# Two-layer encoder with attention, convolution, spatial gating and gated feed-forward

A Trainium2 kernel in Tile, and a series of changes to it. Each change is traced through the code, then its result is given.

The kernel keeps the transposed activations `x` in SBUF for both layers and streams the projection weights through the `raw` and `split` pools, where ScalarE and VectorE cut each half chunk into a high and a low part. Every projection runs three TensorE matmuls per 128-row block into a `ps` bank, and for those that read `xs` VectorE or ScalarE applies the row norm afterwards through `rc`, `bc` or `bc2`. Attention, a 31-tap convolution and a spatial gating branch fill the `hm` tiles, which the output projection reads before the feed-forward part reuses them in three groups. The convolution is issued with lowered priority so that VectorE runs it beside the projections. The framework inserts the waits between engines from each tile's reads and writes, and a tag's slot passes on only after every access to its earlier tile.

## The kernel

This version passes the check below.

~~~python
import math
from contextlib import ExitStack
import numpy as np
import concourse.bass as bass
import concourse.tile as tile
from concourse import mybir
from concourse._compat import with_exitstack
F32 = mybir.dt.float32
F32R = mybir.dt.float32r
AF = mybir.ActivationFunctionType
ALU = mybir.AluOpType
AX = mybir.AxisListType
PSUM = bass.MemoryType.PSUM
P = 128
D = 2048
S = 256
DEPTH = 2
KT = D // P
NQ, NKV = 8, 2
FF = 5632
FT = FF // P
TAPS = 31
HALO = TAPS // 2
EPS = 1e-6
NEG = -3.0e38
SCALE = 1.0 / math.sqrt(128.0)
CH = 2048
HC = CH // 2
OFF_Q, OFF_K, OFF_V, OFF_CA, OFF_CG, OFF_U, OFF_VS = 0, 1024, 1280, 1536, 2048, 2560, 3072
MIX_FIRST = [0, 1, 2, 3, 4, 5, 6, 7, 12, 13, 14, 15]
MIX_CONV = [8, 9, 10, 11]
N_EARLY = 8
CONV_LATER = 1200
OUT_REST = [(late, m) for i in range(8) for late, m in ((0, 8 + i), (1, i))]
THIRDS = [(0, 16), (16, 16), (32, 12)]
C_G1, C_G2, C_GF = 0, 32, 64
C_L = 80
L_W, L_B, L_CG, L_CB, L_SINK, L_N = 0, 124, 128, 132, 136, 144
C_N = C_L + DEPTH * L_N
T_ID, T_MASK, T_COS, T_SIN, T_N = 0, 128, 640, 896, 1152
class Weights:
    AHEAD = 3
    def __init__(self, nc, w, raw_pool, split_pool):
        self.nc, self.w = nc, w
        self.n = w.shape[0]
        self.raw_pool, self.split_pool = raw_pool, split_pool
        self.raw, self.parts = {}, {}
        self.loaded = self.split_done = 0
        self.cur, self.off = -1, HC
    def load(self, pieces=1):
        i = self.loaded
        if i >= self.n:
            return
        t = self.raw_pool.tile([P, CH], F32, tag="raw", name=f"raw{i}")
        for k in range(pieces):
            c = slice(k * CH // pieces, (k + 1) * CH // pieces)
            self.nc.sync.dma_start(t[:, c], self.w[i, :, c])
        self.raw[i] = t
        self.loaded += 1
    def split(self, pieces=1):
        i = self.split_done
        if i >= 2 * self.n:
            return
        r = self.raw[i // 2][:, i % 2 * HC:(i % 2 + 1) * HC]
        h = self.split_pool.tile([P, HC], F32R, tag="wh", name=f"wh{i}")
        lo = self.split_pool.tile([P, HC], F32R, tag="wl", name=f"wl{i}")
        for k in range(pieces):
            c = slice(k * HC // pieces, (k + 1) * HC // pieces)
            self.nc.scalar.copy(out=h[:, c], in_=r[:, c])
            self.nc.vector.tensor_tensor(
                out=lo[:, c], in0=r[:, c], in1=h[:, c].bitcast(F32), op=ALU.subtract
            )
        self.parts[i] = (h, lo)
        self.split_done += 1
        if i % 2 == 1:
            self.raw.pop(i // 2)
            self.load()
    def take(self, n):
        if self.off == HC:
            self.parts.pop(self.cur, None)
            self.cur += 1
            self.off = 0
            while self.split_done <= min(self.cur + self.AHEAD, 2 * self.n - 1):
                self.split()
        h, lo = self.parts[self.cur]
        c = slice(self.off, self.off + n)
        self.off += n
        return h[:, c], lo[:, c]
@with_exitstack
def encoder_kernel(
    ctx: ExitStack,
    tc: tile.TileContext,
    xT: bass.AP,
    w: bass.AP,
    cst: bass.AP,
    lrow: bass.AP,
    tab: bass.AP,
    out: bass.AP,
):
    nc = tc.nc
    consts = ctx.enter_context(tc.tile_pool(name="consts", bufs=1))
    acts = ctx.enter_context(tc.tile_pool(name="acts", bufs=1))
    raw_pool = ctx.enter_context(tc.tile_pool(name="raw", bufs=3))
    split_pool = ctx.enter_context(tc.tile_pool(name="split", bufs=4))
    tmp = ctx.enter_context(tc.tile_pool(name="tmp", bufs=2))
    ps = ctx.enter_context(tc.tile_pool(name="ps", bufs=4, space=PSUM))
    pm = ctx.enter_context(tc.tile_pool(name="pm", bufs=3, space=PSUM))
    W = Weights(nc, w, raw_pool, split_pool)
    cs = consts.tile([P, C_N], F32, name="cs")
    tb = consts.tile([P, T_N], F32, name="tb")
    ones = consts.tile([P, P], F32, name="ones")
    eps = consts.tile([P, 1], F32, name="eps")
    mhalf = consts.tile([P, 2], F32, name="mhalf")
    zero = consts.tile([P, 1], F32, name="zero")
    nc.vector.memset(ones, 1.0)
    nc.vector.memset(eps, EPS)
    nc.vector.memset(mhalf, -0.5)
    nc.vector.memset(zero, 0.0)
    ident = tb[:, T_ID:T_ID + P]
    x = [acts.tile([P, S], F32, name=f"x{k}") for k in range(KT)]
    xs = [acts.tile([P, 2 * S], F32R, name=f"xs{k}") for k in range(KT)]
    hm = [acts.tile([P, 2, 2 * S], F32R, name=f"hm{k}") for k in range(KT // 2)]
    nc.sync.dma_start(cs, cst)
    nc.sync.dma_start(x[0], xT[:, 0, :])
    nc.sync.dma_start(x[1], xT[:, 1, :])
    W.load(pieces=4)
    for k in range(2, KT):
        nc.sync.dma_start(x[k], xT[:, k, :])
        if k in (5, 11):
            W.load()
    nc.sync.dma_start(tb, tab)
    def lcol(l, c, n=1):
        o = C_L + l * L_N + c
        return cs[:, o:o + n]
    def hm_part(i, part):
        return hm[i // 2][:, i % 2, part * S:(part + 1) * S]
    def hilo(dst_hi, dst_lo, src):
        nc.scalar.copy(out=dst_hi, in_=src)
        nc.vector.tensor_tensor(
            out=dst_lo, in0=src, in1=dst_hi.bitcast(F32), op=ALU.subtract
        )
    class Sums:
        def __init__(self, name):
            self.acc = tmp.tile([P, S], F32, tag="sqacc", name=f"sqacc_{name}")
            self.n = 0
        def add(self, k):
            if self.n == 0:
                nc.scalar.activation(self.acc, x[k], AF.Square)
            else:
                q = tmp.tile([P, S], F32, tag="sq", name="sq")
                nc.scalar.activation(q, x[k], AF.Square)
                nc.vector.tensor_tensor(out=self.acc, in0=self.acc, in1=q, op=ALU.add)
            self.n += 1
    def feed(k, gcol, sums):
        g = cs[:, gcol + k:gcol + k + 1]
        nc.scalar.activation(xs[k][:, :S], x[k], AF.Copy, scale=g)
        nc.vector.scalar_tensor_tensor(
            out=xs[k][:, S:], in0=x[k], scalar=g, in1=xs[k][:, :S].bitcast(F32),
            op0=ALU.mult, op1=ALU.subtract,
        )
        sums.add(k)
    def rstd_col(sq, n, name, own=""):
        pc = pm.tile([P, 512], F32, tag="pm" + own, name=f"pc_{name}", bufs=1 if own else 3)
        for t in range(2):
            nc.tensor.matmul(
                pc[:, t:t + 1], sq[:, t * P:(t + 1) * P], ones[:, 0:1], start=True, stop=True
            )
        c0 = tmp.tile([P, 2], F32, tag="c0" + own, name=f"c0_{name}")
        nc.vector.tensor_scalar(
            out=c0, in0=pc[:, 0:2], scalar1=1.0 / n, scalar2=EPS, op0=ALU.mult, op1=ALU.add
        )
        c1 = tmp.tile([P, 2], F32, tag="c1" + own, name=f"c1_{name}", bufs=3)
        nc.gpsimd.tensor_tensor(out=c1, in0=c0, in1=mhalf, op=ALU.pow)
        dg = tmp.tile([P, 2, P], F32, tag="dg" + own, name=f"dg_{name}", bufs=1)
        for t in range(2):
            nc.vector.tensor_scalar(
                out=dg[:, t, :], in0=ident, scalar1=c1[:, t:t + 1], scalar2=None, op0=ALU.mult
            )
        return c1, dg
    def rstd_bc(dg, name, own=""):
        pb = pm.tile([P, 512], F32, tag="pm" + own, name=f"pb_{name}", bufs=1 if own else 3)
        nc.tensor.matmul(
            pb[:, :S], ones, dg.rearrange("p a b -> p (a b)"), start=True, stop=True
        )
        r = tmp.tile([P, S], F32, tag="rbc" + own, name=f"rbc_{name}", bufs=1 if own else 2)
        nc.scalar.copy(out=r, in_=pb[:, :S])
        return r
    def norm(sums, name):
        col, dg = rstd_col(sums.acc, D, name)
        return col, rstd_bc(dg, name)
    def three(acc, wh, wl, xh, xl, first, last):
        nc.tensor.matmul(acc, wh, xh, start=first, stop=False)
        nc.tensor.matmul(acc, wh, xl, start=False, stop=False)
        nc.tensor.matmul(acc, wl, xh, start=False, stop=last)
    def xs_part(k, part):
        return xs[k][:, part * S:(part + 1) * S]
    def proj(kts, part, g):
        accs = [ps.tile([P, 512], F32, tag="ps", name=f"acc{i}") for i in range(g)]
        for i, k in enumerate(kts):
            wh, wl = W.take(g * P)
            for j in range(g):
                c = slice(j * P, (j + 1) * P)
                three(accs[j][:, :S], wh[:, c], wl[:, c], part(k, 0), part(k, 1),
                      i == 0, i == len(kts) - 1)
        return accs
    def proj_tok(width, g):
        accs = [ps.tile([P, 512], F32, tag="ps", name=f"acct{i}") for i in range(2)]
        for k in range(KT):
            wh, wl = W.take(width)
            for t in range(2):
                xh = xs[k][:, t * P:(t + 1) * P]
                xl = xs[k][:, S + t * P:S + (t + 1) * P]
                a = accs[t][:, :width]
                nc.tensor.matmul(a, xh, wh, start=(k == 0), stop=False)
                nc.tensor.matmul(a, xh, wl, start=False, stop=False)
                nc.tensor.matmul(a, xl, wh, start=False, stop=(k == KT - 1))
        return accs
    SWAP = [i + 16 if i < 16 else i - 16 for i in range(32)]
    def rope(t):
        sw = tmp.tile([32, 2, S], F32, tag="sw", name="sw", bufs=1)
        nc.vector.stream_shuffle(sw, t[:32], SWAP)
        cos = tb[:32, T_COS:T_COS + S].unsqueeze(1).to_broadcast([32, 2, S])
        sin = tb[:32, T_SIN:T_SIN + S].unsqueeze(1).to_broadcast([32, 2, S])
        nc.vector.tensor_tensor(out=sw, in0=sw, in1=sin, op=ALU.mult)
        nc.vector.tensor_tensor(out=t[:32], in0=t[:32], in1=cos, op=ALU.mult)
        nc.vector.tensor_tensor(out=t[:32], in0=t[:32], in1=sw, op=ALU.add)
    def scores(l, p, t, qT, kT, sc):
        g = p // 2
        pS = pm.tile([P, 2, S], F32, tag="pm", name="pS")
        for hh in range(2):
            nc.tensor.matmul(
                pS[:, hh, :], qT[:, hh, t * P:(t + 1) * P], kT[:, g, :], start=True, stop=True
            )
        sm = tmp.tile([P, 2, S + 1], F32, tag="sm", name="sm", bufs=4)
        mask = tb[:, T_MASK + t * S:T_MASK + (t + 1) * S].unsqueeze(1).to_broadcast([P, 2, S])
        nc.vector.scalar_tensor_tensor(
            out=sm[:, :, :S], in0=pS, scalar=sc[:, t:t + 1], in1=mask, op0=ALU.mult, op1=ALU.add
        )
        nc.vector.tensor_copy(sm[:, :, S], lcol(l, L_SINK + 2 * p, 2))
        nm = tmp.tile([P, 2], F32, tag="nm", name="nm", bufs=4)
        nc.vector.tensor_reduce(out=nm, in_=sm, axis=AX.X, op=ALU.max, negate=True)
        den = tmp.tile([P, 2], F32, tag="den", name="den", bufs=4)
        for hh in range(2):
            nc.scalar.activation(
                sm[:, hh, :], sm[:, hh, :], AF.Exp, bias=nm[:, hh:hh + 1],
                accum_out=den[:, hh:hh + 1],
            )
        rd = tmp.tile([P, 2], F32, tag="rd", name="rd", bufs=4)
        nc.vector.reciprocal(rd, den)
        for hh in range(2):
            nc.scalar.activation(
                sm[:, hh, :S], sm[:, hh, :S], AF.Copy, scale=rd[:, hh:hh + 1]
            )
        return sm
    def mix_values(p, t, sm, v):
        g = p // 2
        pT = pm.tile([P, 4, P], F32, tag="pm", name="pT")
        for hh in range(2):
            for kt in range(2):
                nc.tensor.transpose(
                    pT[:, 2 * hh + kt, :], sm[:, hh, kt * P:(kt + 1) * P], ident
                )
        pts = tmp.tile([P, 4, P], F32, tag="pts", name="pts")
        nc.scalar.copy(out=pts, in_=pT)
        po = pm.tile([P, 4, P], F32, tag="pm", name="po")
        for hh in range(2):
            for kt in range(2):
                nc.tensor.matmul(
                    po[:, hh, :], v[:, kt, g * P:(g + 1) * P], pts[:, 2 * hh + kt, :],
                    start=(kt == 0), stop=(kt == 1),
                )
        hilo(
            hm[p][:, :, t * P:(t + 1) * P], hm[p][:, :, S + t * P:S + (t + 1) * P], po[:, :2, :]
        )
    def glu(acc_a, acc_g, bc, cp):
        zg = tmp.tile([P, S], F32, tag="z", name="zg")
        nc.vector.tensor_tensor(out=zg, in0=acc_g[:, :S], in1=bc, op=ALU.mult)
        sg = tmp.tile([P, S], F32, tag="z2", name="sg")
        nc.scalar.activation(sg, zg, AF.Sigmoid)
        za = tmp.tile([P, S], F32, tag="z", name="za")
        nc.vector.tensor_tensor(out=za, in0=acc_a[:, :S], in1=bc, op=ALU.mult)
        nc.vector.tensor_tensor(out=cp[:, HALO:HALO + S], in0=za, in1=sg, op=ALU.mult)
    def conv_pair(l, pair, cpads, ys):
        for t in range(TAPS):
            for c in pair:
                cp, y, wt = cpads[c], ys[c], lcol(l, L_W + c * TAPS + t)
                if t == 0:
                    nc.vector.tensor_scalar(
                        out=y, in0=cp[:, 0:S], scalar1=wt, scalar2=lcol(l, L_B + c),
                        op0=ALU.mult, op1=ALU.add,
                    )
                else:
                    nc.vector.scalar_tensor_tensor(
                        out=y, in0=cp[:, t:t + S], scalar=wt, in1=y,
                        op0=ALU.mult, op1=ALU.add,
                    )
    def conv_norm(l, ys):
        s = tmp.tile([P, S], F32, tag="cs", name="csum", bufs=1)
        nc.vector.tensor_tensor(out=s, in0=ys[0], in1=ys[1], op=ALU.add)
        nc.vector.tensor_tensor(out=s, in0=s, in1=ys[2], op=ALU.add)
        nc.vector.tensor_tensor(out=s, in0=s, in1=ys[3], op=ALU.add)
        pmean = pm.tile([P, 512], F32, tag="pmc", name="pmean", bufs=1)
        nc.tensor.matmul(pmean[:, :S], ones, s, start=True, stop=True)
        mean = tmp.tile([P, S], F32, tag="cz", name="mean", bufs=1)
        nc.scalar.mul(mean, pmean[:, :S], 1.0 / 512)
        s2 = tmp.tile([P, S], F32, tag="cs", name="csq", bufs=1)
        for c in range(4):
            nc.vector.tensor_tensor(out=ys[c], in0=ys[c], in1=mean, op=ALU.subtract)
            if c == 0:
                nc.scalar.activation(s2, ys[c], AF.Square)
            else:
                q = tmp.tile([P, S], F32, tag="csq", name="cq", bufs=1)
                nc.scalar.activation(q, ys[c], AF.Square)
                nc.vector.tensor_tensor(out=s2, in0=s2, in1=q, op=ALU.add)
        _, dg = rstd_col(s2, 512, "cv", "c")
        r = rstd_bc(dg, "cv", "c")
        for c in range(4):
            nc.vector.tensor_tensor(out=ys[c], in0=ys[c], in1=r, op=ALU.mult)
            nc.scalar.activation(
                ys[c], ys[c], AF.Silu, bias=lcol(l, L_CB + c), scale=lcol(l, L_CG + c)
            )
            hilo(hm_part(8 + c, 0), hm_part(8 + c, 1), ys[c])
    def sgu_v(l, t, acc, rc, lr):
        vg = tmp.tile([P, 512], F32, tag="vg", name="vg")
        nc.scalar.activation(vg, acc, AF.Gelu, scale=rc[:, t:t + 1])
        st = tmp.tile([P, 6], F32, tag="bst", name="bst")
        nc.vector.bn_stats(out=st, in_=vg)
        mv = tmp.tile([P, 2], F32, tag="bmv", name="bmv")
        nc.vector.bn_aggr(out=mv, in_=st)
        ve = tmp.tile([P, 1], F32, tag="bve", name="bve")
        nc.vector.tensor_scalar(out=ve, in0=mv[:, 1:2], scalar1=EPS, scalar2=None, op0=ALU.add)
        rs = tmp.tile([P, 1], F32, tag="brs", name="brs")
        nc.gpsimd.tensor_tensor(out=rs, in0=ve, in1=mhalf[:, 0:1], op=ALU.pow)
        nc.vector.scalar_tensor_tensor(
            out=vg, in0=vg, scalar=mv[:, 0:1], in1=lr[:, 0:512], op0=ALU.subtract, op1=ALU.mult
        )
        nc.vector.scalar_tensor_tensor(
            out=vg, in0=vg, scalar=rs, in1=lr[:, 512:1024], op0=ALU.mult, op1=ALU.add
        )
        return vg
    def sgu_mix(vn, lr, spb):
        for h in range(4):
            psp = pm.tile([P, 4, P], F32, tag="pm", name="psp")
            for t in range(2):
                nc.tensor.matmul(
                    psp[:, t, :], vn[t][:, h * P:(h + 1) * P],
                    lr[:, 1536 + h * P:1536 + (h + 1) * P], start=True, stop=True,
                )
            bs = lr[:, 1024 + h * P:1024 + (h + 1) * P].unsqueeze(1).to_broadcast([P, 2, P])
            nc.vector.tensor_tensor(
                out=spb[h].rearrange("p (a b) -> p a b", a=2), in0=psp[:, :2, :], in1=bs,
                op=ALU.add,
            )
    def sgu_u(h, acc, bc, spb):
        z = tmp.tile([P, S], F32, tag="z", name="zu")
        nc.vector.tensor_tensor(out=z, in0=acc[:, :S], in1=bc, op=ALU.mult)
        ug = tmp.tile([P, S], F32, tag="z2", name="ug")
        nc.scalar.activation(ug, z, AF.Gelu)
        m = tmp.tile([P, S], F32, tag="z", name="mu")
        nc.vector.tensor_tensor(out=m, in0=ug, in1=spb[h], op=ALU.mult)
        hilo(hm_part(12 + h, 0), hm_part(12 + h, 1), m)
    W.split(pieces=2)
    sums = Sums("in")
    for k in range(KT):
        feed(k, C_G1, sums)
        if k % 4 == 1 and k < 10:
            W.split()
    for l in range(DEPTH):
        rc, bc = norm(sums, f"a{l}")
        lr = consts.tile([P, 2048], F32, tag="lr", name=f"lr{l}")
        nc.sync.dma_start(lr, lrow[l])
        cpads = [tmp.tile([P, S + 2 * HALO], F32, tag="cpad", name=f"cpad{c}", bufs=4)
                 for c in range(4)]
        ys = [tmp.tile([P, S], F32, tag="cy", name=f"cy{c}", bufs=4) for c in range(4)]
        for c in range(4):
            nc.gpsimd.memset(cpads[c][:, :HALO], 0.0)
            nc.gpsimd.memset(cpads[c][:, HALO + S:], 0.0)
        accs = proj(range(KT), xs_part, 4)
        for c in range(2):
            glu(accs[c], accs[2 + c], bc, cpads[c])
        with tc.high_priority(offset=-CONV_LATER):
            conv_pair(l, (0, 1), cpads, ys)
        sc = tmp.tile([P, 2], F32, tag="sc", name="sc")
        nc.vector.tensor_scalar(out=sc, in0=rc, scalar1=SCALE, scalar2=None, op0=ALU.mult)
        for c in range(2, 4):
            a = proj(range(KT), xs_part, 1)[0]
            g = proj(range(KT), xs_part, 1)[0]
            glu(a, g, bc, cpads[c])
        with tc.high_priority(offset=-CONV_LATER):
            conv_pair(l, (2, 3), cpads, ys)
            conv_norm(l, ys)
        kT = tmp.tile([P, 2, S], F32, tag="kT", name="kT", bufs=1)
        for g in range(2):
            a = proj(range(KT), xs_part, 1)[0]
            nc.vector.tensor_tensor(out=kT[:, g, :], in0=a[:, :S], in1=bc, op=ALU.mult)
        rope(kT)
        v = tmp.tile([P, 2, S], F32, tag="v", name="v", bufs=1)
        va = proj_tok(256, 1)
        for t in range(2):
            nc.scalar.activation(v[:, t, :], va[t][:, :S], AF.Copy, scale=rc[:, t:t + 1])
        before = []
        for p in range(4):
            qT = tmp.tile([P, 2, S], F32, tag="qT", name="qT", bufs=2)
            for hh in range(2):
                a = proj(range(KT), xs_part, 1)[0]
                nc.scalar.copy(out=qT[:, hh, :], in_=a[:, :S])
            rope(qT)
            now = [(p, t, scores(l, p, t, qT, kT, sc), v) for t in range(2)]
            for args in before:
                mix_values(*args)
            before = now
        for args in before:
            mix_values(*args)
        va = proj_tok(512, 1)
        vn = [sgu_v(l, t, va[t], rc, lr) for t in range(2)]
        spb = [tmp.tile([P, S], F32, tag="spb", name=f"spb{h}", bufs=4) for h in range(4)]
        sgu_mix(vn, lr, spb)
        for h in range(4):
            sgu_u(h, proj(range(KT), xs_part, 1)[0], bc, spb)
        sums = Sums(f"f{l}")
        def residual(m, a):
            nc.vector.tensor_tensor(out=x[m], in0=x[m], in1=a[:, :S], op=ALU.add)
        def finish(m, kts):
            residual(m, proj(kts, hm_part, 1)[0])
            feed(m, C_G2 + l * KT, sums)
        for m, a in enumerate(proj(MIX_FIRST, hm_part, 4)):
            residual(m, a)
        for m in range(4, N_EARLY):
            residual(m, proj(MIX_FIRST, hm_part, 1)[0])
        for kind, m in OUT_REST:
            finish(m, MIX_CONV if kind else MIX_FIRST + MIX_CONV)
        _, bc2 = norm(sums, f"b{l}")
        last_layer = l == DEPTH - 1
        sums = Sums(f"n{l}")
        for f0, fn in THIRDS:
            for j in range(fn):
                ag = proj(range(KT), xs_part, 1)[0]
                au = proj(range(KT), xs_part, 1)[0]
                z = tmp.tile([P, S], F32, tag="z", name="zf")
                nc.vector.tensor_tensor(out=z, in0=ag[:, :S], in1=bc2, op=ALU.mult)
                sg = tmp.tile([P, S], F32, tag="z2", name="sf")
                nc.scalar.activation(sg, z, AF.Silu)
                u = tmp.tile([P, S], F32, tag="z", name="uf")
                nc.vector.tensor_tensor(out=u, in0=au[:, :S], in1=bc2, op=ALU.mult)
                h = tmp.tile([P, S], F32, tag="z", name="hf")
                nc.vector.tensor_tensor(out=h, in0=u, in1=sg, op=ALU.mult)
                hilo(hm_part(j, 0), hm_part(j, 1), h)
            for m in range(KT):
                a = proj(range(fn), hm_part, 1)[0]
                nc.vector.tensor_tensor(out=x[m], in0=x[m], in1=a[:, :S], op=ALU.add)
                if f0 + fn == FT:
                    if last_layer:
                        sums.add(m)
                        nc.scalar.activation(
                            x[m], x[m], AF.Copy, scale=cs[:, C_GF + m:C_GF + m + 1]
                        )
                    else:
                        feed(m, C_G1 + (l + 1) * KT, sums)
    _, r = norm(sums, "fin")
    for k in range(KT):
        nc.vector.tensor_tensor(out=x[k], in0=x[k], in1=r, op=ALU.mult)
        nc.sync.dma_start(out[:, k, :], x[k])
def _pack_weights(w_in, w_out, w_gate, w_up, w_down):
    total = DEPTH * (w_in.shape[1] * w_in.shape[2] + D * D + 3 * D * FF)
    chunks = np.empty((total // (P * CH), P, CH), np.float32)
    pos = [0]
    def put(m, kts, col, g):
        n = len(kts) * g
        rows = m.reshape(-1, P, m.shape[1])
        seg = rows[list(kts), :, col:col + g].transpose(1, 0, 2).reshape(P, n)
        done = 0
        while done < n:
            c, o = divmod(pos[0], CH)
            k = min(n - done, CH - o)
            chunks[c, :, o:o + k] = seg[:, done:done + k]
            done += k
            pos[0] += k
    full = range(KT)
    for l in range(DEPTH):
        wi = w_in[l]
        first = np.concatenate(
            [wi[:, OFF_CA:OFF_CA + 256], wi[:, OFF_CG:OFF_CG + 256]], axis=1
        )
        put(first, full, 0, 512)
        for c in range(2, 4):
            put(wi, full, OFF_CA + c * P, P)
            put(wi, full, OFF_CG + c * P, P)
        for g in range(NKV):
            put(wi, full, OFF_K + g * P, P)
        put(wi, full, OFF_V, 256)
        for h in range(NQ):
            put(wi, full, OFF_Q + h * P, P)
        put(wi, full, OFF_VS, 512)
        for h in range(4):
            put(wi, full, OFF_U + h * P, P)
        put(w_out[l], MIX_FIRST, 0, 512)
        for m in range(4, N_EARLY):
            put(w_out[l], MIX_FIRST, m * P, P)
        for late, m in OUT_REST:
            put(w_out[l], MIX_CONV if late else MIX_FIRST + MIX_CONV, m * P, P)
        for f0, fn in THIRDS:
            for j in range(f0, f0 + fn):
                put(w_gate[l], full, j * P, P)
                put(w_up[l], full, j * P, P)
            for m in range(KT):
                put(w_down[l], range(f0, f0 + fn), m * P, P)
    assert pos[0] == chunks.shape[0] * CH
    return chunks
def _tables():
    tab = np.zeros((P, T_N), np.float32)
    tab[:, T_ID:T_ID + P] = np.eye(P, dtype=np.float32)
    q = np.arange(S)[:, None]
    k = np.arange(S)[None, :]
    mask = np.where(np.abs(q - k) <= 128, 0.0, NEG).astype(np.float32)
    tab[:, T_MASK:T_MASK + S] = mask[:P]
    tab[:, T_MASK + S:T_MASK + 2 * S] = mask[P:]
    pos = np.arange(S, dtype=np.float32)
    inv = np.float32(500000.0) ** (-np.arange(0, 32, 2, dtype=np.float32) / np.float32(32))
    ang = inv[:, None].astype(np.float32) * pos[None, :]
    tab[:16, T_COS:T_COS + S] = np.cos(ang)
    tab[16:32, T_COS:T_COS + S] = np.cos(ang)
    tab[:16, T_SIN:T_SIN + S] = -np.sin(ang)
    tab[16:32, T_SIN:T_SIN + S] = np.sin(ang)
    return tab
def _rows(a):
    return np.broadcast_to(a.reshape(1, -1), (P, a.size))
def kernel(**inputs):
    import concourse.bacc as _bacc
    from concourse.bass_utils import run_bass_kernel_spmd as _run
    a = {k: np.asarray(v) for k, v in inputs.items()}
    cst = np.empty((P, C_N), np.float32)
    lrow = np.empty((DEPTH, P, 2048), np.float32)
    cst[:, C_GF:C_GF + KT] = a["final_norm_g"].reshape(KT, P).T
    for l in range(DEPTH):
        cst[:, C_G1 + l * KT:C_G1 + (l + 1) * KT] = a["mix_norm_g"][l].reshape(KT, P).T
        cst[:, C_G2 + l * KT:C_G2 + (l + 1) * KT] = a["ffn_norm_g"][l].reshape(KT, P).T
        o = C_L + l * L_N
        cw = a["conv_dw_w"][l].reshape(TAPS, 4, P).transpose(2, 1, 0)
        cst[:, o + L_W:o + L_W + 4 * TAPS] = cw.reshape(P, 4 * TAPS)
        cst[:, o + L_B:o + L_B + 4] = a["conv_dw_b"][l].reshape(4, P).T
        cst[:, o + L_CG:o + L_CG + 4] = a["conv_ln_g"][l].reshape(4, P).T
        cst[:, o + L_CB:o + L_CB + 4] = a["conv_ln_b"][l].reshape(4, P).T
        cst[:, o + L_SINK:o + L_SINK + 8] = _rows(a["sink"][l])
        lrow[l, :, 0:512] = _rows(a["sgu_ln_g"][l])
        lrow[l, :, 512:1024] = _rows(a["sgu_ln_b"][l])
        lrow[l, :, 1024:1536] = _rows(a["sgu_b"][l])
        lrow[l, :, 1536:2048] = a["sgu_w"][l].transpose(2, 0, 1).reshape(P, 512)
    arrays = {
        "xT": np.ascontiguousarray(a["x"].reshape(S, KT, P).transpose(2, 1, 0)),
        "w": _pack_weights(a["w_in"], a["w_out"], a["w_gate"], a["w_up"], a["w_down"]),
        "cst": cst,
        "lrow": lrow,
        "tab": _tables(),
    }
    nc = _bacc.Bacc("TRN2", target_bir_lowering=False, num_devices=1)
    args = [
        nc.dram_tensor(k, v.shape, mybir.dt.from_np(v.dtype), kind="ExternalInput").ap()
        for k, v in arrays.items()
    ]
    args.append(nc.dram_tensor("out", (P, KT, S), F32, kind="ExternalOutput").ap())
    with tile.TileContext(nc, schedule_with_timeline_sim=True) as tc:
        encoder_kernel(tc, *args)
    r = _run(nc, [arrays], core_ids=[0])
    got = r.results[0]["out"]
    return np.ascontiguousarray(got.transpose(2, 1, 0).reshape(1, S, D))
~~~

## The check

Each version is built for the chip and then run in the instruction-level simulator with its race detector on. The run must end, and the outputs must be finite and agree with the reference within bounds. A version can fail by a data race (a PSUM bank conflict among them), a semaphore race, a deadlock, NaN or inf, wrong values, a read of memory that it has not written, or a refusal by the build. The simulator fills memory that was never written with NaN and refuses most reads of bytes that still belong to an earlier tile. Tile gives a tile its slot at its first write; tiles of one tag take their slots in the order in which the code first writes them, while other ready work may be reordered; a deadlock over slots is found when the kernel is built.

## Change 1, to the kernel above

~~~diff
--- before.py
+++ after.py
@@ -103,8 +103,8 @@
     raw_pool = ctx.enter_context(tc.tile_pool(name="raw", bufs=3))
     split_pool = ctx.enter_context(tc.tile_pool(name="split", bufs=4))
     tmp = ctx.enter_context(tc.tile_pool(name="tmp", bufs=2))
-    ps = ctx.enter_context(tc.tile_pool(name="ps", bufs=4, space=PSUM))
-    pm = ctx.enter_context(tc.tile_pool(name="pm", bufs=3, space=PSUM))
+    ps = ctx.enter_context(tc.tile_pool(name="ps", bufs=5, space=PSUM))
+    pm = ctx.enter_context(tc.tile_pool(name="pm", bufs=2, space=PSUM))
     W = Weights(nc, w, raw_pool, split_pool)
     cs = consts.tile([P, C_N], F32, name="cs")
     tb = consts.tile([P, T_N], F32, name="tb")
@@ -160,7 +160,7 @@
         )
         sums.add(k)
     def rstd_col(sq, n, name, own=""):
-        pc = pm.tile([P, 512], F32, tag="pm" + own, name=f"pc_{name}", bufs=1 if own else 3)
+        pc = pm.tile([P, 512], F32, tag="pm" + own, name=f"pc_{name}", bufs=1 if own else 2)
         for t in range(2):
             nc.tensor.matmul(
                 pc[:, t:t + 1], sq[:, t * P:(t + 1) * P], ones[:, 0:1], start=True, stop=True
@@ -178,7 +178,7 @@
             )
         return c1, dg
     def rstd_bc(dg, name, own=""):
-        pb = pm.tile([P, 512], F32, tag="pm" + own, name=f"pb_{name}", bufs=1 if own else 3)
+        pb = pm.tile([P, 512], F32, tag="pm" + own, name=f"pb_{name}", bufs=1 if own else 2)
         nc.tensor.matmul(
             pb[:, :S], ones, dg.rearrange("p a b -> p (a b)"), start=True, stop=True
         )
@@ -224,7 +224,7 @@
         nc.vector.tensor_tensor(out=sw, in0=sw, in1=sin, op=ALU.mult)
         nc.vector.tensor_tensor(out=t[:32], in0=t[:32], in1=cos, op=ALU.mult)
         nc.vector.tensor_tensor(out=t[:32], in0=t[:32], in1=sw, op=ALU.add)
-    def scores(l, p, t, qT, kT, sc):
+    def attention(l, p, t, qT, kT, v, sc):
         g = p // 2
         pS = pm.tile([P, 2, S], F32, tag="pm", name="pS")
         for hh in range(2):
@@ -251,9 +251,6 @@
             nc.scalar.activation(
                 sm[:, hh, :S], sm[:, hh, :S], AF.Copy, scale=rd[:, hh:hh + 1]
             )
-        return sm
-    def mix_values(p, t, sm, v):
-        g = p // 2
         pT = pm.tile([P, 4, P], F32, tag="pm", name="pT")
         for hh in range(2):
             for kt in range(2):
@@ -398,19 +395,14 @@
         va = proj_tok(256, 1)
         for t in range(2):
             nc.scalar.activation(v[:, t, :], va[t][:, :S], AF.Copy, scale=rc[:, t:t + 1])
-        before = []
         for p in range(4):
             qT = tmp.tile([P, 2, S], F32, tag="qT", name="qT", bufs=2)
             for hh in range(2):
                 a = proj(range(KT), xs_part, 1)[0]
                 nc.scalar.copy(out=qT[:, hh, :], in_=a[:, :S])
             rope(qT)
-            now = [(p, t, scores(l, p, t, qT, kT, sc), v) for t in range(2)]
-            for args in before:
-                mix_values(*args)
-            before = now
-        for args in before:
-            mix_values(*args)
+            for t in range(2):
+                attention(l, p, t, qT, kT, v, sc)
         va = proj_tok(512, 1)
         vn = [sgu_v(l, t, va[t], rc, lr) for t in range(2)]
         spb = [tmp.tile([P, S], F32, tag="spb", name=f"spb{h}", bufs=4) for h in range(4)]
@@ -442,7 +434,7 @@
                 nc.scalar.activation(sg, z, AF.Silu)
                 u = tmp.tile([P, S], F32, tag="z", name="uf")
                 nc.vector.tensor_tensor(out=u, in0=au[:, :S], in1=bc2, op=ALU.mult)
-                h = tmp.tile([P, S], F32, tag="z", name="hf")
+                h = tmp.tile([P, S], F32, tag="z3", name="hf")
                 nc.vector.tensor_tensor(out=h, in0=u, in1=sg, op=ALU.mult)
                 hilo(hm_part(j, 0), hm_part(j, 1), h)
             for m in range(KT):
~~~

The change rebalances PSUM to five `ps` and two `pm` slots, fuses `scores` and `mix_values` into one `attention` call per token tile, and gives the feed-forward `hf` tile its own tag `z3`. Two things are to be checked: whether all SBUF pools, with the `z3` slots added, fit in a partition, and whether two `pm` slots let `pS`, `pT` and `po` each obtain a slot in order.

`consts` holds `cs` (1,472 B per partition), `tb` (4,608 B), `ones` (512 B), three small tiles padded to 32 B each and `lr` (8,192 B), together 14,880 B. `acts` takes 81,920 B, `raw` 24,576 B and `split` 32,768 B. The four pools sum to 154,144 B. The `tmp` tags other than `z3` sum to 56,960 B. `h = tmp.tile([P, S], F32, tag="z3", name="hf")` names no `bufs`, so it adds two slots of 1,024 B and `tmp` asks for 59,008 B. The Trainium skill (SBUF — State Buffer) gives 224 KiB less 16 KiB of descriptor scratch, 212,992 B. That leaves at most 58,848 B, which is at least 160 B too few.

In `attention`, the `scalar_tensor_tensor` into `sm` reads `pS` before `pT` is written, and the copy into `pts` reads `pT` before `po` is written. Two `pm` slots therefore serve them in order. The fault is in SBUF: `tmp` cannot be placed, so the build stops.

Verdict: the build refuses it.

Result: the version was refused by the build.

~~~text
ValueError: Not enough space for pool "tmp" with 57.625 kb per partition, max_allocated=0 in MemoryType.SB. There was 57.3125 kb per partition left
  Pool allocated at kernel.py:105
  line 554, in kernel: encoder_kernel(tc, *args)
~~~

## Change 2, to the kernel above

~~~diff
--- before.py
+++ after.py
@@ -103,7 +103,7 @@
     raw_pool = ctx.enter_context(tc.tile_pool(name="raw", bufs=3))
     split_pool = ctx.enter_context(tc.tile_pool(name="split", bufs=4))
     tmp = ctx.enter_context(tc.tile_pool(name="tmp", bufs=2))
-    ps = ctx.enter_context(tc.tile_pool(name="ps", bufs=4, space=PSUM))
+    ps = ctx.enter_context(tc.tile_pool(name="ps", bufs=5, space=PSUM))
     pm = ctx.enter_context(tc.tile_pool(name="pm", bufs=3, space=PSUM))
     W = Weights(nc, w, raw_pool, split_pool)
     cs = consts.tile([P, C_N], F32, name="cs")
@@ -159,30 +159,30 @@
             op0=ALU.mult, op1=ALU.subtract,
         )
         sums.add(k)
-    def rstd_col(sq, n, name, own=""):
-        pc = pm.tile([P, 512], F32, tag="pm" + own, name=f"pc_{name}", bufs=1 if own else 3)
+    def rstd_col(sq, n, name):
+        pc = pm.tile([P, 512], F32, tag="pm", name=f"pc_{name}")
         for t in range(2):
             nc.tensor.matmul(
                 pc[:, t:t + 1], sq[:, t * P:(t + 1) * P], ones[:, 0:1], start=True, stop=True
             )
-        c0 = tmp.tile([P, 2], F32, tag="c0" + own, name=f"c0_{name}")
+        c0 = tmp.tile([P, 2], F32, tag="c0", name=f"c0_{name}")
         nc.vector.tensor_scalar(
             out=c0, in0=pc[:, 0:2], scalar1=1.0 / n, scalar2=EPS, op0=ALU.mult, op1=ALU.add
         )
-        c1 = tmp.tile([P, 2], F32, tag="c1" + own, name=f"c1_{name}", bufs=3)
+        c1 = tmp.tile([P, 2], F32, tag="c1", name=f"c1_{name}", bufs=3)
         nc.gpsimd.tensor_tensor(out=c1, in0=c0, in1=mhalf, op=ALU.pow)
-        dg = tmp.tile([P, 2, P], F32, tag="dg" + own, name=f"dg_{name}", bufs=1)
+        dg = tmp.tile([P, 2, P], F32, tag="dg", name=f"dg_{name}")
         for t in range(2):
             nc.vector.tensor_scalar(
                 out=dg[:, t, :], in0=ident, scalar1=c1[:, t:t + 1], scalar2=None, op0=ALU.mult
             )
         return c1, dg
-    def rstd_bc(dg, name, own=""):
-        pb = pm.tile([P, 512], F32, tag="pm" + own, name=f"pb_{name}", bufs=1 if own else 3)
+    def rstd_bc(dg, name):
+        pb = pm.tile([P, 512], F32, tag="pm", name=f"pb_{name}")
         nc.tensor.matmul(
             pb[:, :S], ones, dg.rearrange("p a b -> p (a b)"), start=True, stop=True
         )
-        r = tmp.tile([P, S], F32, tag="rbc" + own, name=f"rbc_{name}", bufs=1 if own else 2)
+        r = tmp.tile([P, S], F32, tag="rbc", name=f"rbc_{name}")
         nc.scalar.copy(out=r, in_=pb[:, :S])
         return r
     def norm(sums, name):
@@ -224,7 +224,7 @@
         nc.vector.tensor_tensor(out=sw, in0=sw, in1=sin, op=ALU.mult)
         nc.vector.tensor_tensor(out=t[:32], in0=t[:32], in1=cos, op=ALU.mult)
         nc.vector.tensor_tensor(out=t[:32], in0=t[:32], in1=sw, op=ALU.add)
-    def scores(l, p, t, qT, kT, sc):
+    def attention(l, p, t, qT, kT, v, sc):
         g = p // 2
         pS = pm.tile([P, 2, S], F32, tag="pm", name="pS")
         for hh in range(2):
@@ -251,9 +251,6 @@
             nc.scalar.activation(
                 sm[:, hh, :S], sm[:, hh, :S], AF.Copy, scale=rd[:, hh:hh + 1]
             )
-        return sm
-    def mix_values(p, t, sm, v):
-        g = p // 2
         pT = pm.tile([P, 4, P], F32, tag="pm", name="pT")
         for hh in range(2):
             for kt in range(2):
@@ -299,9 +296,9 @@
         nc.vector.tensor_tensor(out=s, in0=ys[0], in1=ys[1], op=ALU.add)
         nc.vector.tensor_tensor(out=s, in0=s, in1=ys[2], op=ALU.add)
         nc.vector.tensor_tensor(out=s, in0=s, in1=ys[3], op=ALU.add)
-        pmean = pm.tile([P, 512], F32, tag="pmc", name="pmean", bufs=1)
+        pmean = pm.tile([P, 512], F32, tag="pm", name="pmean")
         nc.tensor.matmul(pmean[:, :S], ones, s, start=True, stop=True)
-        mean = tmp.tile([P, S], F32, tag="cz", name="mean", bufs=1)
+        mean = tmp.tile([P, S], F32, tag="z", name="mean")
         nc.scalar.mul(mean, pmean[:, :S], 1.0 / 512)
         s2 = tmp.tile([P, S], F32, tag="cs", name="csq", bufs=1)
         for c in range(4):
@@ -309,17 +306,19 @@
             if c == 0:
                 nc.scalar.activation(s2, ys[c], AF.Square)
             else:
-                q = tmp.tile([P, S], F32, tag="csq", name="cq", bufs=1)
+                q = tmp.tile([P, S], F32, tag="sq", name="cq")
                 nc.scalar.activation(q, ys[c], AF.Square)
                 nc.vector.tensor_tensor(out=s2, in0=s2, in1=q, op=ALU.add)
-        _, dg = rstd_col(s2, 512, "cv", "c")
-        r = rstd_bc(dg, "cv", "c")
+        _, dg = rstd_col(s2, 512, "cv")
+        r = rstd_bc(dg, "cv")
         for c in range(4):
-            nc.vector.tensor_tensor(out=ys[c], in0=ys[c], in1=r, op=ALU.mult)
+            yn = tmp.tile([P, S], F32, tag="z", name="yn")
+            nc.vector.tensor_tensor(out=yn, in0=ys[c], in1=r, op=ALU.mult)
+            sl = tmp.tile([P, S], F32, tag="z2", name="sl")
             nc.scalar.activation(
-                ys[c], ys[c], AF.Silu, bias=lcol(l, L_CB + c), scale=lcol(l, L_CG + c)
-            )
-            hilo(hm_part(8 + c, 0), hm_part(8 + c, 1), ys[c])
+                sl, yn, AF.Silu, bias=lcol(l, L_CB + c), scale=lcol(l, L_CG + c)
+            )
+            hilo(hm_part(8 + c, 0), hm_part(8 + c, 1), sl)
     def sgu_v(l, t, acc, rc, lr):
         vg = tmp.tile([P, 512], F32, tag="vg", name="vg")
         nc.scalar.activation(vg, acc, AF.Gelu, scale=rc[:, t:t + 1])
@@ -398,19 +397,14 @@
         va = proj_tok(256, 1)
         for t in range(2):
             nc.scalar.activation(v[:, t, :], va[t][:, :S], AF.Copy, scale=rc[:, t:t + 1])
-        before = []
         for p in range(4):
             qT = tmp.tile([P, 2, S], F32, tag="qT", name="qT", bufs=2)
             for hh in range(2):
                 a = proj(range(KT), xs_part, 1)[0]
                 nc.scalar.copy(out=qT[:, hh, :], in_=a[:, :S])
             rope(qT)
-            now = [(p, t, scores(l, p, t, qT, kT, sc), v) for t in range(2)]
-            for args in before:
-                mix_values(*args)
-            before = now
-        for args in before:
-            mix_values(*args)
+            for t in range(2):
+                attention(l, p, t, qT, kT, v, sc)
         va = proj_tok(512, 1)
         vn = [sgu_v(l, t, va[t], rc, lr) for t in range(2)]
         spb = [tmp.tile([P, S], F32, tag="spb", name=f"spb{h}", bufs=4) for h in range(4)]
@@ -442,7 +436,7 @@
                 nc.scalar.activation(sg, z, AF.Silu)
                 u = tmp.tile([P, S], F32, tag="z", name="uf")
                 nc.vector.tensor_tensor(out=u, in0=au[:, :S], in1=bc2, op=ALU.mult)
-                h = tmp.tile([P, S], F32, tag="z", name="hf")
+                h = tmp.tile([P, S], F32, tag="z3", name="hf")
                 nc.vector.tensor_tensor(out=h, in0=u, in1=sg, op=ALU.mult)
                 hilo(hm_part(j, 0), hm_part(j, 1), h)
             for m in range(KT):
~~~

The change gives `ps` a fifth slot, fuses attention, moves `hf` to `z3`, and makes `conv_norm` use the shared `pm`, `z`, `z2`, `sq`, `dg` and `rbc` tags. Two things are to be checked: whether the delayed `conv_norm` tiles and the main path's tiles obtain shared slots without a circular wait, and whether `ps` and `pm` together stay within the eight PSUM banks.

`pmean`, `pc_cv` and `pb_cv` now use `tag="pm"`. They are read by `nc.scalar.mul`, the `c0` operation and the copy into `r`, each before the next `pm` tile in the code. Four subtractions read `mean` before the first `yn`; Silu reads `yn`, `hilo` reads `sl`, and the add into `s2` reads `cq`, all within their own trip. In `rbc`, `bc` lives until `sgu_u` while `r` serves four multiplies: two tiles in two slots. `dg` has one live tile of two, `c1` two of three. Tiles of a tag are first written in code order, so the earliest unissued instruction waits only on earlier code. `CONV_LATER` postpones work but closes no circle.

`ps` takes five banks and `pm` three. The Trainium skill (PSUM — Partial Sum Buffer) gives eight banks of 2 KiB, and the largest tile, 512 fp32, fills one. In SBUF, `z3` adds 2,048 B while `rbcc`, `cz`, `csq`, `c0c` and `c1c` return 3,232 B.

Verdict: it passes the check.

Result: the version passed the check.

## Change 3, to the kernel above

~~~diff
--- before.py
+++ after.py
@@ -103,8 +103,8 @@
     raw_pool = ctx.enter_context(tc.tile_pool(name="raw", bufs=3))
     split_pool = ctx.enter_context(tc.tile_pool(name="split", bufs=4))
     tmp = ctx.enter_context(tc.tile_pool(name="tmp", bufs=2))
-    ps = ctx.enter_context(tc.tile_pool(name="ps", bufs=4, space=PSUM))
-    pm = ctx.enter_context(tc.tile_pool(name="pm", bufs=3, space=PSUM))
+    ps = ctx.enter_context(tc.tile_pool(name="ps", bufs=5, space=PSUM))
+    pm = ctx.enter_context(tc.tile_pool(name="pm", bufs=2, space=PSUM))
     W = Weights(nc, w, raw_pool, split_pool)
     cs = consts.tile([P, C_N], F32, name="cs")
     tb = consts.tile([P, T_N], F32, name="tb")
@@ -160,7 +160,7 @@
         )
         sums.add(k)
     def rstd_col(sq, n, name, own=""):
-        pc = pm.tile([P, 512], F32, tag="pm" + own, name=f"pc_{name}", bufs=1 if own else 3)
+        pc = pm.tile([P, 512], F32, tag="pm" + own, name=f"pc_{name}", bufs=1 if own else 2)
         for t in range(2):
             nc.tensor.matmul(
                 pc[:, t:t + 1], sq[:, t * P:(t + 1) * P], ones[:, 0:1], start=True, stop=True
@@ -178,7 +178,7 @@
             )
         return c1, dg
     def rstd_bc(dg, name, own=""):
-        pb = pm.tile([P, 512], F32, tag="pm" + own, name=f"pb_{name}", bufs=1 if own else 3)
+        pb = pm.tile([P, 512], F32, tag="pm" + own, name=f"pb_{name}", bufs=1 if own else 2)
         nc.tensor.matmul(
             pb[:, :S], ones, dg.rearrange("p a b -> p (a b)"), start=True, stop=True
         )
@@ -224,7 +224,7 @@
         nc.vector.tensor_tensor(out=sw, in0=sw, in1=sin, op=ALU.mult)
         nc.vector.tensor_tensor(out=t[:32], in0=t[:32], in1=cos, op=ALU.mult)
         nc.vector.tensor_tensor(out=t[:32], in0=t[:32], in1=sw, op=ALU.add)
-    def scores(l, p, t, qT, kT, sc):
+    def attention(l, p, t, qT, kT, v, sc):
         g = p // 2
         pS = pm.tile([P, 2, S], F32, tag="pm", name="pS")
         for hh in range(2):
@@ -251,9 +251,6 @@
             nc.scalar.activation(
                 sm[:, hh, :S], sm[:, hh, :S], AF.Copy, scale=rd[:, hh:hh + 1]
             )
-        return sm
-    def mix_values(p, t, sm, v):
-        g = p // 2
         pT = pm.tile([P, 4, P], F32, tag="pm", name="pT")
         for hh in range(2):
             for kt in range(2):
@@ -398,19 +395,14 @@
         va = proj_tok(256, 1)
         for t in range(2):
             nc.scalar.activation(v[:, t, :], va[t][:, :S], AF.Copy, scale=rc[:, t:t + 1])
-        before = []
         for p in range(4):
             qT = tmp.tile([P, 2, S], F32, tag="qT", name="qT", bufs=2)
             for hh in range(2):
                 a = proj(range(KT), xs_part, 1)[0]
                 nc.scalar.copy(out=qT[:, hh, :], in_=a[:, :S])
             rope(qT)
-            now = [(p, t, scores(l, p, t, qT, kT, sc), v) for t in range(2)]
-            for args in before:
-                mix_values(*args)
-            before = now
-        for args in before:
-            mix_values(*args)
+            for t in range(2):
+                attention(l, p, t, qT, kT, v, sc)
         va = proj_tok(512, 1)
         vn = [sgu_v(l, t, va[t], rc, lr) for t in range(2)]
         spb = [tmp.tile([P, S], F32, tag="spb", name=f"spb{h}", bufs=4) for h in range(4)]
~~~

The change moves one PSUM slot from `pm` to `ps` and replaces the deferred `scores` and `mix_values` calls with a single `attention` call per token tile. Two things are to be checked: whether two `pm` slots suffice for the order in which `pS`, `pT`, `po` and the norm tiles are written and released, and whether `ps`, `pm` and `pmc` together fit eight PSUM banks.

The `pm` tiles are first written in this order per layer: `pc` and `pb` of the first norm, then `pS`, `pT`, `po` for eight `attention` calls, four `psp`, and `pc` and `pb` of the second norm. Their last readers are the `c0` operation, the copy into `r`, the `scalar_tensor_tensor` into `sm`, the copy into `pts`, `hilo`, and the add into `spb[h]`. Each reader stands before the next `pm` tile in the code. One tile at a time is therefore live in code order, and the second slot only adds overlap. Every request for the tag agrees on two slots, since `bufs=1 if own else 2` matches the pool. `v` and `g` are set before `po` uses them.

`ps` has five slots, `pm` two, and `pmc` one for `pmean`, `pc_cv` and `pb_cv`, whose readers also precede the next of them. The largest tile is 512 fp32, one 2 KiB bank, so 5 + 2 + 1 fills exactly eight banks. `proj` with `g` = 4 needs four of the five `ps` slots.

Verdict: it passes the check.

Result: the version passed the check.

## Change 4, on top of change 3

~~~diff
--- before.py
+++ after.py
@@ -103,8 +103,8 @@
     raw_pool = ctx.enter_context(tc.tile_pool(name="raw", bufs=3))
     split_pool = ctx.enter_context(tc.tile_pool(name="split", bufs=4))
     tmp = ctx.enter_context(tc.tile_pool(name="tmp", bufs=2))
-    ps = ctx.enter_context(tc.tile_pool(name="ps", bufs=5, space=PSUM))
-    pm = ctx.enter_context(tc.tile_pool(name="pm", bufs=2, space=PSUM))
+    ps = ctx.enter_context(tc.tile_pool(name="ps", bufs=4, space=PSUM))
+    pm = ctx.enter_context(tc.tile_pool(name="pm", bufs=3, space=PSUM))
     W = Weights(nc, w, raw_pool, split_pool)
     cs = consts.tile([P, C_N], F32, name="cs")
     tb = consts.tile([P, T_N], F32, name="tb")
@@ -117,18 +117,24 @@
     nc.vector.memset(mhalf, -0.5)
     nc.vector.memset(zero, 0.0)
     ident = tb[:, T_ID:T_ID + P]
-    x = [acts.tile([P, S], F32, name=f"x{k}") for k in range(KT)]
+    warm = consts.tile([P, 1], F32, name="warm")
+    nc.scalar.activation(warm, zero, AF.Sigmoid)
+    x4 = [acts.tile([P, 4, S], F32, name=f"x{k}") for k in range(KT // 4)]
+    x = [x4[k // 4][:, k % 4, :] for k in range(KT)]
     xs = [acts.tile([P, 2 * S], F32R, name=f"xs{k}") for k in range(KT)]
     hm = [acts.tile([P, 2, 2 * S], F32R, name=f"hm{k}") for k in range(KT // 2)]
-    nc.sync.dma_start(cs, cst)
+    nc.sync.dma_start(cs[:, :KT], cst[:, :KT])
     nc.sync.dma_start(x[0], xT[:, 0, :])
-    nc.sync.dma_start(x[1], xT[:, 1, :])
     W.load(pieces=4)
-    for k in range(2, KT):
+    for k in range(1, 4):
         nc.sync.dma_start(x[k], xT[:, k, :])
-        if k in (5, 11):
-            W.load()
-    nc.sync.dma_start(tb, tab)
+    W.load(pieces=2)
+    for k in range(4, 8):
+        nc.sync.dma_start(x[k], xT[:, k, :])
+    W.load(pieces=2)
+    nc.sync.dma_start(tb[:, :P], tab[:, :P])
+    for k in range(8, KT):
+        nc.sync.dma_start(x[k], xT[:, k, :])
     def lcol(l, c, n=1):
         o = C_L + l * L_N + c
         return cs[:, o:o + n]
~~~

The change restores four `ps` and three `pm` slots, adds a `warm` activation, groups `x` into four-block `x4` tiles, and reorders and narrows the opening loads. Two things are to be checked: whether accesses through the `x` views of `x4` are ordered correctly against their loads, and whether every column of `cs` and `tb` that is read has been written before.

Each `x[k]` is the range `x4[k // 4][:, k % 4, :]`, so 16 loads write 16 disjoint ranges. Each load stands before `feed(k, C_G1, sums)`, and the framework orders a read of a tile after its earlier write, so the views hold. The `cs` load now writes columns 0 to 15 and the `tb` load 0 to 127, while `conv_pair` reads `cs` at column 80 and `rope` reads `tb` from column 640. That is a fault, but it is met only when instructions execute.

The diff opens `pm` with `bufs=3`, while `rstd_col` and `rstd_bc` in the version it starts from keep `bufs=1 if own else 2`. `norm(sums, f"a{l}")` comes first in layer 0, so `pc_a0` and `pb_a0` establish tag `pm` with two slots. The first `attention` call reaches `pS = pm.tile([P, 2, S], F32, tag="pm", name="pS")`, which names no `bufs` and takes the pool's three. Tiles of one tag share one slot count, so the build is refused at `pS`, before anything executes.

Verdict: the build refuses it.

Result: the version was refused by the build.

~~~text
AssertionError: In a pool, same tags must have the same bufs, align_bytes and offset, but bufs 3 != 2 or align_bytes 32 != 32 or offset None != None for pm
  line 560, in kernel: encoder_kernel(tc, *args)
  line 411, in encoder_kernel: attention(l, p, t, qT, kT, v, sc)
  line 235, in attention: pS = pm.tile([P, 2, S], F32, tag="pm", name="pS")
~~~

## Change 5, on top of change 3

~~~diff
--- before.py
+++ after.py
@@ -182,7 +182,7 @@
         nc.tensor.matmul(
             pb[:, :S], ones, dg.rearrange("p a b -> p (a b)"), start=True, stop=True
         )
-        r = tmp.tile([P, S], F32, tag="rbc" + own, name=f"rbc_{name}", bufs=1 if own else 2)
+        r = tmp.tile([P, S], F32, tag="rbc" + own, name=f"rbc_{name}")
         nc.scalar.copy(out=r, in_=pb[:, :S])
         return r
     def norm(sums, name):
~~~

The change drops the explicit `bufs` from the `r` tile in `rstd_bc`, so that `rbcc` takes the `tmp` pool's default of two slots, as `rbc` already has. Two things are to be checked: whether the SBUF pools still fit in a partition with the second `rbcc` slot, and whether `bc` stays valid in its `rbc` slot until its last reader.

Per partition, `consts` takes 14,880 B, `acts` 81,920 B, `raw` 24,576 B and `split` 32,768 B, together 154,144 B. In the version it starts from, the `tmp` tags sum to 56,960 B. The second `rbcc` slot is one `[P, S]` fp32 tile, 1,024 B, which makes 57,984 B. The sum is 212,128 B, and 224 KiB less 16 KiB of descriptor scratch leaves about 212,800 B. The pools fit.

Tag `rbc` keeps two slots, now from the pool's default. Its tiles come in the order `a0`, `b0`, `a1`, `b1`, `fin`. `bc` of a layer is read by `glu`, by the scaling of `kT` and lastly by `sgu_u`; `bc2` is written after that in the code and read by the feed-forward part. `a1` takes a slot only when all accesses to the tile in it are done, and the last reader of `a0` lies before `b0`. The convolution's `r` has tag `rbcc` with one tile per layer, so two slots serve its two tiles without a wait.

Verdict: it passes the check.

Result: the version passed the check.

## Change 6, on top of change 5

~~~diff
--- before.py
+++ after.py
@@ -171,7 +171,7 @@
         )
         c1 = tmp.tile([P, 2], F32, tag="c1" + own, name=f"c1_{name}", bufs=3)
         nc.gpsimd.tensor_tensor(out=c1, in0=c0, in1=mhalf, op=ALU.pow)
-        dg = tmp.tile([P, 2, P], F32, tag="dg" + own, name=f"dg_{name}", bufs=1)
+        dg = tmp.tile([P, 2, P], F32, tag="dg" + own, name=f"dg_{name}")
         for t in range(2):
             nc.vector.tensor_scalar(
                 out=dg[:, t, :], in0=ident, scalar1=c1[:, t:t + 1], scalar2=None, op0=ALU.mult
@@ -298,7 +298,7 @@
         nc.vector.tensor_tensor(out=s, in0=s, in1=ys[3], op=ALU.add)
         pmean = pm.tile([P, 512], F32, tag="pmc", name="pmean", bufs=1)
         nc.tensor.matmul(pmean[:, :S], ones, s, start=True, stop=True)
-        mean = tmp.tile([P, S], F32, tag="cz", name="mean", bufs=1)
+        mean = tmp.tile([P, S], F32, tag="cz", name="mean")
         nc.scalar.mul(mean, pmean[:, :S], 1.0 / 512)
         s2 = tmp.tile([P, S], F32, tag="cs", name="csq", bufs=1)
         for c in range(4):
@@ -306,17 +306,19 @@
             if c == 0:
                 nc.scalar.activation(s2, ys[c], AF.Square)
             else:
-                q = tmp.tile([P, S], F32, tag="csq", name="cq", bufs=1)
+                q = tmp.tile([P, S], F32, tag="csq", name="cq")
                 nc.scalar.activation(q, ys[c], AF.Square)
                 nc.vector.tensor_tensor(out=s2, in0=s2, in1=q, op=ALU.add)
         _, dg = rstd_col(s2, 512, "cv", "c")
         r = rstd_bc(dg, "cv", "c")
         for c in range(4):
-            nc.vector.tensor_tensor(out=ys[c], in0=ys[c], in1=r, op=ALU.mult)
+            yn = tmp.tile([P, S], F32, tag="cz", name="yn")
+            nc.vector.tensor_tensor(out=yn, in0=ys[c], in1=r, op=ALU.mult)
+            sl = tmp.tile([P, S], F32, tag="cz2", name="sl")
             nc.scalar.activation(
-                ys[c], ys[c], AF.Silu, bias=lcol(l, L_CB + c), scale=lcol(l, L_CG + c)
-            )
-            hilo(hm_part(8 + c, 0), hm_part(8 + c, 1), ys[c])
+                sl, yn, AF.Silu, bias=lcol(l, L_CB + c), scale=lcol(l, L_CG + c)
+            )
+            hilo(hm_part(8 + c, 0), hm_part(8 + c, 1), sl)
     def sgu_v(l, t, acc, rc, lr):
         vg = tmp.tile([P, 512], F32, tag="vg", name="vg")
         nc.scalar.activation(vg, acc, AF.Gelu, scale=rc[:, t:t + 1])
@@ -434,7 +436,7 @@
                 nc.scalar.activation(sg, z, AF.Silu)
                 u = tmp.tile([P, S], F32, tag="z", name="uf")
                 nc.vector.tensor_tensor(out=u, in0=au[:, :S], in1=bc2, op=ALU.mult)
-                h = tmp.tile([P, S], F32, tag="z", name="hf")
+                h = tmp.tile([P, S], F32, tag="z3", name="hf")
                 nc.vector.tensor_tensor(out=h, in0=u, in1=sg, op=ALU.mult)
                 hilo(hm_part(j, 0), hm_part(j, 1), h)
             for m in range(KT):
~~~

The change gives `dg`, `dgc`, `cz` and `csq` two slots each, writes the convolution's normalised and activated values to new `yn` and `sl` tiles, and moves `hf` to tag `z3`. Two things are to be checked: whether `mean` and the `yn` tiles can share tag `cz` without a lost value or circular wait, and whether all SBUF pools fit in a partition.

`mean` is the first `cz` tile of a layer and is read by four subtractions. The `yn` tiles are written only after `r`, which depends through `s2` on all four. The readers of `mean` are done by then, so `yn` of `c` = 0 and of `c` = 1 take the two slots. `c` = 2 waits for the Silu that read the first `yn`. Every wait points to earlier code, so sharing `cz` loses nothing and closes no circle.

In the version it starts from, `tmp` takes 57,984 B per partition, with `rbcc` at two slots. `dg`, `dgc`, `cz` and `csq` each gain one slot of 1,024 B, together 4,096 B. The new tags `cz2` and `z3` take two such slots each, another 4,096 B. `tmp` now asks for 66,176 B. `consts` (14,880 B), `acts` (81,920 B), `raw` (24,576 B) and `split` (32,768 B) take 154,144 B. Of 208 KiB, 212,992 B, that leaves at most 58,848 B. The request is at least 7,328 B too large, so `tmp` cannot be placed and the build stops.

Verdict: the build refuses it.

Result: the version was refused by the build.

~~~text
ValueError: Not enough space for pool "tmp" with 64.625 kb per partition, max_allocated=0 in MemoryType.SB. There was 57.3125 kb per partition left
  Pool allocated at kernel.py:105
  line 556, in kernel: encoder_kernel(tc, *args)
~~~

## Change 7, on top of change 3

~~~diff
--- before.py
+++ after.py
@@ -306,7 +306,7 @@
             if c == 0:
                 nc.scalar.activation(s2, ys[c], AF.Square)
             else:
-                q = tmp.tile([P, S], F32, tag="csq", name="cq", bufs=1)
+                q = tmp.tile([P, S], F32, tag="csq", name="cq")
                 nc.scalar.activation(q, ys[c], AF.Square)
                 nc.vector.tensor_tensor(out=s2, in0=s2, in1=q, op=ALU.add)
         _, dg = rstd_col(s2, 512, "cv", "c")
~~~

The change removes `bufs=1` from the `cq` tile in `conv_norm`, so that tag `csq` takes the `tmp` pool's default of two slots. Two things are to be checked: whether each `cq` square is added into `s2` before its slot is written again, and whether the SBUF pools fit in a partition with the extra `csq` slot.

At `c` = 0 ScalarE writes the square straight into `s2`. At `c` = 1, 2 and 3 it writes `q`, and VectorE reads it in `nc.vector.tensor_tensor(out=s2, in0=s2, in1=q, op=ALU.add)`. Each `csq` tile thus has one writer and one reader, and the add of one trip stands before the Square of the next in the code. With two slots, the squares for `c` = 1 and 2 can both be waiting, and the one for `c` = 3 takes a slot only after the add for `c` = 1 has read it. The adds rewrite `s2` in place and are ordered by it. `s2` itself has tag `cs`, so it shares no slot with `q`.

The extra slot is 1,024 B per partition. `tmp` goes from 56,960 B to 57,984 B. `consts` takes 14,880 B, `acts` 81,920 B, `raw` 24,576 B and `split` 32,768 B. The sum is 212,128 B against about 212,800 B, so every pool is placed.

Verdict: it passes the check.

Result: the version passed the check.

## Change 8, on top of change 2

~~~diff
--- before.py
+++ after.py
@@ -103,7 +103,7 @@
     raw_pool = ctx.enter_context(tc.tile_pool(name="raw", bufs=3))
     split_pool = ctx.enter_context(tc.tile_pool(name="split", bufs=4))
     tmp = ctx.enter_context(tc.tile_pool(name="tmp", bufs=2))
-    ps = ctx.enter_context(tc.tile_pool(name="ps", bufs=5, space=PSUM))
+    ps = ctx.enter_context(tc.tile_pool(name="ps", bufs=4, space=PSUM))
     pm = ctx.enter_context(tc.tile_pool(name="pm", bufs=3, space=PSUM))
     W = Weights(nc, w, raw_pool, split_pool)
     cs = consts.tile([P, C_N], F32, name="cs")
@@ -117,18 +117,24 @@
     nc.vector.memset(mhalf, -0.5)
     nc.vector.memset(zero, 0.0)
     ident = tb[:, T_ID:T_ID + P]
-    x = [acts.tile([P, S], F32, name=f"x{k}") for k in range(KT)]
+    warm = consts.tile([P, 1], F32, name="warm")
+    nc.scalar.activation(warm, zero, AF.Sigmoid)
+    x4 = [acts.tile([P, 4, S], F32, name=f"x{k}") for k in range(KT // 4)]
+    x = [x4[k // 4][:, k % 4, :] for k in range(KT)]
     xs = [acts.tile([P, 2 * S], F32R, name=f"xs{k}") for k in range(KT)]
     hm = [acts.tile([P, 2, 2 * S], F32R, name=f"hm{k}") for k in range(KT // 2)]
-    nc.sync.dma_start(cs, cst)
+    nc.sync.dma_start(cs[:, :KT], cst[:, :KT])
     nc.sync.dma_start(x[0], xT[:, 0, :])
-    nc.sync.dma_start(x[1], xT[:, 1, :])
     W.load(pieces=4)
-    for k in range(2, KT):
+    for k in range(1, 4):
         nc.sync.dma_start(x[k], xT[:, k, :])
-        if k in (5, 11):
-            W.load()
-    nc.sync.dma_start(tb, tab)
+    W.load(pieces=2)
+    for k in range(4, 8):
+        nc.sync.dma_start(x[k], xT[:, k, :])
+    W.load(pieces=2)
+    nc.sync.dma_start(tb[:, :P], tab[:, :P])
+    for k in range(8, KT):
+        nc.sync.dma_start(x[k], xT[:, k, :])
     def lcol(l, c, n=1):
         o = C_L + l * L_N + c
         return cs[:, o:o + n]
~~~

The change reduces `ps` to four slots, adds a `warm` activation, groups `x` into `x4` tiles, and reorders and narrows the opening loads. Two things are to be checked: whether every column of `cs` and `tb` that a later instruction reads is loaded first, and whether the `x` views of `x4` keep each block's load ordered before its readers.

`nc.sync.dma_start(cs[:, :KT], cst[:, :KT])` is the load of `cs`, and it writes columns 0 to 15 of 368. `feed(k, C_G1, sums)` reads exactly those. The first tap of `conv_pair` in layer 0 passes `scalar1=wt` and `scalar2=lcol(l, L_B + c)`; with `C_L` = 80 and `L_B` = 124 these are columns 80 and 204, which the load does not cover. The `tb` load likewise writes columns 0 to 127, while `rope` reads from `T_COS` = 640. `cs` is met first: the taps are ready once `glu` has filled `cpads[0]`, whereas `rope(kT)` needs six more projections of 48 matmuls each. `CONV_LATER` lowers the taps' priority but leaves them ready for VectorE while `rope` has no input.

Each `x[k]` is the range `x4[k // 4][:, k % 4, :]`, its load stands before `feed`, and the framework orders a read of a tile after its earlier write, so the views hold. The tap's read of `cs` takes bytes that were never written.

Verdict: it reads memory that it has not written, or goes out of bounds.

Result: the version read memory that it had not written, or went out of bounds.

~~~text
RuntimeError: Attempt to read data for sbuf tensor cs_76 (id: 6) accessed memory that's uninitialized
~~~

## Change 9, on top of change 3

~~~diff
--- before.py
+++ after.py
@@ -298,7 +298,7 @@
         nc.vector.tensor_tensor(out=s, in0=s, in1=ys[3], op=ALU.add)
         pmean = pm.tile([P, 512], F32, tag="pmc", name="pmean", bufs=1)
         nc.tensor.matmul(pmean[:, :S], ones, s, start=True, stop=True)
-        mean = tmp.tile([P, S], F32, tag="cz", name="mean", bufs=1)
+        mean = tmp.tile([P, S], F32, tag="cz", name="mean")
         nc.scalar.mul(mean, pmean[:, :S], 1.0 / 512)
         s2 = tmp.tile([P, S], F32, tag="cs", name="csq", bufs=1)
         for c in range(4):
~~~

The change removes `bufs=1` from the `mean` tile in `conv_norm`, so that tag `cz` takes the `tmp` pool's default of two slots. Two things are to be checked: whether the SBUF pools fit in a partition with the extra `cz` slot, and whether each layer's `mean` stays intact until the last subtraction from `ys` has read it.

Per partition, `consts` takes 14,880 B, `acts` 81,920 B (16 `x`, 16 `xs`, 8 `hm`), `raw` 24,576 B and `split` 32,768 B, together 154,144 B. The `tmp` tags of the version it starts from sum to 56,960 B. The second `cz` slot holds one `[P, S]` fp32 tile, 1,024 B, so `tmp` takes 57,984 B. The sum is 212,128 B. SBUF offers 224 KiB less 16 KiB of descriptor scratch, about 212,800 B, so the pools fit.

`nc.scalar.mul(mean, pmean[:, :S], 1.0 / 512)` is the one writer of `mean`. Its readers are the four VectorE operations with `in1=mean, op=ALU.subtract`, one for each `ys[c]`. The framework orders each of them after the write, and a slot passes on only after all of a tile's accesses. Tag `cz` has one tile per layer, so with `DEPTH` = 2 a slot is free whenever one of its two tiles is first written. `q` and `s2` use the tags `csq` and `cs`, so they cannot reach `mean`.

Verdict: it passes the check.

Result: the version passed the check.

## Change 10, on top of change 3

~~~diff
--- before.py
+++ after.py
@@ -372,6 +372,8 @@
         for c in range(4):
             nc.gpsimd.memset(cpads[c][:, :HALO], 0.0)
             nc.gpsimd.memset(cpads[c][:, HALO + S:], 0.0)
+        if l == 0:
+            nc.sync.dma_start(cs[:, KT:], cst[:, KT:])
         accs = proj(range(KT), xs_part, 4)
         for c in range(2):
             glu(accs[c], accs[2 + c], bc, cpads[c])
@@ -386,6 +388,10 @@
         with tc.high_priority(offset=-CONV_LATER):
             conv_pair(l, (2, 3), cpads, ys)
             conv_norm(l, ys)
+        if l == 0:
+            nc.sync.dma_start(tb[:, P:], tab[:, P:])
+        lr = consts.tile([P, 2048], F32, tag="lr", name=f"lr{l}")
+        nc.sync.dma_start(lr, lrow[l])
         kT = tmp.tile([P, 2, S], F32, tag="kT", name="kT", bufs=1)
         for g in range(2):
             a = proj(range(KT), xs_part, 1)[0]
~~~

The change adds first-layer loads of `cs[:, KT:]` and `tb[:, P:]` inside the loop, plus a second `lr` tile and load per layer, keeping the earlier loads. Two things are to be checked: whether the repeated writes of `cs` and `tb` are ordered against all their readers, and whether the single `lr` slot is released by each earlier tile before the next is written.

`nc.sync.dma_start(cs, cst)` still loads all 368 columns, and the added load writes columns 16 to 367 again with the same values. Before it in the code, `feed(k, C_G1, sums)` reads columns 0 to 15 only; `conv_pair` and `attention` read higher columns after it. The `tb[:, P:]` load rewrites columns 128 to 1151. Before it, `rstd_col` reads `ident`, columns 0 to 127, and `rope` and the mask readers follow. The Trainium skill (DMA: Bandwidth & Descriptors) says that a shared queue does not order two DMAs but a wait for the full completion count does. The framework places such waits from the access history, so write follows write and readers follow both.

Tag `lr` has one slot. The first `lr` tile of a layer is touched by its load alone, so the slot is released when that load has completed. The second tile is read by `sgu_v` and `sgu_mix`, and layer 1 writes its first tile after those in the code. Each of the four tiles ends before the next begins.

Verdict: it passes the check.

Result: the version passed the check.

## Change 11, on top of change 3

~~~diff
--- before.py
+++ after.py
@@ -169,9 +169,9 @@
         nc.vector.tensor_scalar(
             out=c0, in0=pc[:, 0:2], scalar1=1.0 / n, scalar2=EPS, op0=ALU.mult, op1=ALU.add
         )
-        c1 = tmp.tile([P, 2], F32, tag="c1" + own, name=f"c1_{name}", bufs=3)
+        c1 = tmp.tile([P, 2], F32, tag="c1", name=f"c1_{name}", bufs=3)
         nc.gpsimd.tensor_tensor(out=c1, in0=c0, in1=mhalf, op=ALU.pow)
-        dg = tmp.tile([P, 2, P], F32, tag="dg" + own, name=f"dg_{name}", bufs=1)
+        dg = tmp.tile([P, 2, P], F32, tag="dg", name=f"dg_{name}")
         for t in range(2):
             nc.vector.tensor_scalar(
                 out=dg[:, t, :], in0=ident, scalar1=c1[:, t:t + 1], scalar2=None, op0=ALU.mult
~~~

The change makes the convolution's norm share tags `c1` and `dg` with the main norms, and gives `dg` the default two slots. Two things are to be checked: whether the three `c1` slots keep `rc` valid until its last reader while `c1_cv` and later tiles are written, and whether the delayed `dg_cv` and the main `dg` tiles obtain slots without a circular wait.

In code order the `c1` tiles of a layer are `c1_a`, `c1_cv` and `c1_b`. `rc` is `c1_a`; its readers are the two `dg` writes, `sc`, the `v` activations and, last, the Gelu in `sgu_v`. Within that span only `c1_cv` is written, so two of three slots are live. `c1_b` is written after `sgu_v`, and the next layer's tile after that. A slot is reused only when all readers of its tile are done, so `rc` stays valid.

Each `dg` tile is read by the matmul in `rstd_bc` directly after its two writes, so one of two slots is live in code order. `dg_b` must follow `dg_cv`, and what `dg_cv` needs, from `glu` and `conv_pair` to `s2`, is all earlier code. `dg_b` needs `sums`, which `finish` forms from the `hm` blocks 8 to 11 that `conv_norm` has written. Every wait points backwards, so no circle forms. In SBUF the second `dg` slot replaces `dgc`, and `c1c` returns 96 B: `tmp` takes 56,864 B, less than the 56,960 B of the version it starts from.

Verdict: it passes the check.

Result: the version passed the check.
